# A change to a kernel

A Trainium2 kernel in Tile. Each change is traced through the code before it is run; then its result is given, and at the end why.

## The inputs

From the reference program:

~~~python
D_MODEL = 1024
BATCH = 1
SEQ = 256
DEPTH = 2
GRID_W = 64
CTX_LEN = 256
HEAD_DIM = 64
ROPE_THETA = 10000.0
A_HEADS = 6
A_KV_HEADS = 2
B_CH = 256
CONV_W = 31
C_HEADS = 6
C_KV_HEADS = 2
WINDOW = 128
BLOCK = 128
A_Q = A_HEADS * HEAD_DIM
A_KV = A_KV_HEADS * HEAD_DIM
C_Q = C_HEADS * HEAD_DIM
C_KV = C_KV_HEADS * HEAD_DIM
D_MIX = A_Q + B_CH + C_Q
D_IN = A_Q + 2 * A_KV + 2 * B_CH + C_Q + 2 * C_KV
N_GROUPS = 4
EXPERTS_PER_GROUP = 8
N_EXPERTS = N_GROUPS * EXPERTS_PER_GROUP
TOP_K = 2
D_EXPERT = 512
MOE_CHUNK = 256
N_MOD = 6
EPS = 1e-6
ATTN_SCALE = HEAD_DIM ** -0.5
kernel_name = "hymba_diffusion_hybrid_hmoe"
_drawn_inputs = setup_inputs
def setup_inputs(seed: int = 0) -> dict:
    key = jax.random.key(seed)
    ks = jax.random.split(key, 32)
    f32 = jnp.float32
    def nrm(k, shape, scale):
        return jax.random.normal(k, shape, f32) * scale
    D = D_MODEL
    return {
        "x": nrm(ks[0], (BATCH, SEQ, D), 1.0),
        "c": nrm(ks[1], (BATCH, D), 1.0),
        "ctx": nrm(ks[2], (BATCH, CTX_LEN, D), 1.0),
        "c_ctx": nrm(ks[3], (D,), 1.0),
        "norm1_g": 1.0 + nrm(ks[4], (DEPTH, D), 0.05),
        "norm2_g": 1.0 + nrm(ks[5], (DEPTH, D), 0.05),
        "w_mod": nrm(ks[6], (DEPTH, D, N_MOD * D), 0.5 * D ** -0.5),
        "b_mod": nrm(ks[7], (DEPTH, N_MOD * D), 0.02),
        "w_in": nrm(ks[8], (DEPTH, D, D_IN), D ** -0.5),
        "q_norm_g": 1.0 + nrm(ks[9], (DEPTH, HEAD_DIM), 0.05),
        "k_norm_g": 1.0 + nrm(ks[10], (DEPTH, HEAD_DIM), 0.05),
        "conv_w": nrm(ks[11], (DEPTH, CONV_W, 1, B_CH), CONV_W ** -0.5),
        "conv_b": nrm(ks[12], (DEPTH, B_CH), 0.02),
        "conv_ln_g": 1.0 + nrm(ks[13], (DEPTH, B_CH), 0.05),
        "conv_ln_b": nrm(ks[14], (DEPTH, B_CH), 0.02),
        "sink": nrm(ks[15], (DEPTH, C_HEADS), 0.5),
        "w_out": nrm(ks[16], (DEPTH, D_MIX, D), D_MIX ** -0.5),
        "w_group": nrm(ks[17], (DEPTH, D, N_GROUPS), D ** -0.5),
        "b_group": nrm(ks[18], (DEPTH, N_GROUPS), 0.01),
        "w_expert": nrm(ks[19], (DEPTH, D, N_EXPERTS), D ** -0.5),
        "b_expert": nrm(ks[20], (DEPTH, N_EXPERTS), 0.01),
        "w_gate": nrm(ks[21], (DEPTH, N_EXPERTS, D, D_EXPERT), D ** -0.5),
        "w_up": nrm(ks[22], (DEPTH, N_EXPERTS, D, D_EXPERT), D ** -0.5),
        "w_down": nrm(ks[23], (DEPTH, N_EXPERTS, D_EXPERT, D), D_EXPERT ** -0.5),
        "final_g": 1.0 + nrm(ks[24], (D,), 0.05),
    }
def setup_inputs(seed=0):
    import zlib
    import numpy as np
    out = dict(_drawn_inputs(seed))
    spreads = {}
    factors = {'norm1_g': 4.501,
     'q_norm_g': 8.0,
     'k_norm_g': 8.0,
     'conv_b': 7.155,
     'conv_ln_g': 4.529,
     'conv_ln_b': 8.0,
     'sink': 8.0,
     'b_group': 5.672,
     'b_expert': 5.447}
    for name, (base, spread) in spreads.items():
        noise = np.random.default_rng([zlib.crc32(name.encode()), seed]).standard_normal(out[name].shape)
        drawn = base * np.exp(spread * noise) if base else spread * noise
        out[name] = __import__('jax').numpy.asarray(drawn.astype(out[name].dtype))
    for name, factor in factors.items():
        out[name] = (out[name] * factor).astype(out[name].dtype)
    return out
~~~

## The kernel

This version passes the check below. Parts that the changes do not touch are left out, as marked.

~~~python
from contextlib import ExitStack
import numpy as np
import concourse.bass as bass
import concourse.tile as tile
from concourse import mybir
from concourse.bass import ds
from concourse._compat import with_exitstack
F32 = mybir.dt.float32
F32R = mybir.dt.float32r
BF = mybir.dt.bfloat16
I32 = mybir.dt.int32
AF = mybir.ActivationFunctionType
# ... lines 13 to 16 left out
D = 1024
KC = D // 128
# ... lines 19 to 30 left out
def trunk(ctx: ExitStack, tc: tile.TileContext, t_in, rope, out, cfg):
    nc = tc.nc
    pe, ve, sc, gp, sp = nc.tensor, nc.vector, nc.scalar, nc.gpsimd, nc.sync
    (x_d, c_d, ctx_d, cctx_d, n1_d, n2_d, wmod_d, bmod_d, win_d, qg_d, kg_d, cw_d, cb_d, lg_d, lb_d,
     sink_d, wout_d, wgrp_d, bgrp_d, wexp_d, bexp_d, wgate_d, wup_d, wdown_d, fg_d) = t_in
    ring = ctx.enter_context(tc.tile_pool(name="ring", bufs=1))
    per = ctx.enter_context(tc.tile_pool(name="per", bufs=1))
    sm = ctx.enter_context(tc.tile_pool(name="sm", bufs=2))
    rt = ctx.enter_context(tc.tile_pool(name="rt", bufs=1))
    k4 = ctx.enter_context(tc.tile_pool(name="k4", bufs=cfg["k4"]))
    k2 = {t: ctx.enter_context(tc.tile_pool(name="k2" + t, bufs=n)) for t, n in cfg["k2"].items() if t != "a"}
    ps2 = ctx.enter_context(tc.tile_pool(name="ps2", bufs=2, space=PSUM))
    ps1 = ctx.enter_context(tc.tile_pool(name="ps1", bufs=4, space=PSUM))
# ... lines 44 to 46 left out
    def K2(name, shape=(128, 512), dt=F32, tag="t"):
        t = k2[tag].tile([shape[0], 256 if tag == "m" else 512], dt, tag="k2" + tag, name=name)
        n = int(np.prod(shape[1:]))
        t = t[:, :n]
        if len(shape) == 3:
            t = t.rearrange("p (a b) -> p a b", a=shape[1])
        elif len(shape) == 4:
            t = t.rearrange("p (a b c) -> p a b c", a=shape[1], b=shape[2])
        return t
# ... lines 56 to 58 left out
        return ps1.tile([128, 512], dt, tag="p1", name=name)
    turn = [0]
    def slot(name):
        turn[0] += 1
        return ring.tile([128, 2048], F32, tag=f"ring{turn[0] % cfg['ring']}", name=name)
# ... lines 64 to 78 left out
    def load_rows_two(srcs, name):
        vs = [slot(name).rearrange("p (k f) -> p k f", f=512) for _ in srcs]
# ... lines 81 to 84 left out
    def load_two(srcs, name):
        vs = [slot(name).rearrange("p (k f) -> p k f", f=512) for _ in srcs]
# ... lines 87 to 147 left out
    for i in range(4):
# ... lines 149 to 151 left out
        xtok.append(t)
# ... lines 153 to 176 left out
    def sqrt_table(after):
        sc.activation(sm.tile([128, 1], F32, name="warm"), after[:, 0:1], AF.Sqrt, scale=0.0)
    csil = K2("csil", (16, 128))
    sc.activation(csil, vec0, AF.Silu)
    sqrt_table(ident)
    pv = P1("pv0")
    pe.transpose(pv[:, 0:16], csil, ident[:16, :16])
    scT = per.tile([128, KC, 32], F32, name="scT")
# ... lines 185 to 190 left out
    xT = per.tile([128, KC, 512], F32, name="xT")
    ssq0 = per.tile([128, 4], F32, name="ssq0")
    for i in range(4):
        scr = K4("sqs")
        sc.activation(scr, xtok[i], AF.Square, accum_out=ssq0[:, i:i + 1])
        pt = P2("xt")
        for k in range(KC):
# ... lines 198 to 213 left out
    mod = [per.tile([128, 6, KC, 2], F32, name=f"mod{l}") for l in range(DEPTH)]
    amod = [per.tile([128, 2, KC, 2], F32, name=f"amod{l}") for l in range(DEPTH)]
    pick = ident.rearrange("p (q r) -> p q r", r=32)[:, :, 0:2]
    def mod_load(l, m, c0, nc, load=load_k):
        f = 128 * nc
        nr = (1024 if load is load_k4 else 2048) // f * 128
        ws = [load(wmod_d[l][nr * a:nr * a + nr, 1024 * m + 128 * c0:1024 * m + 128 * c0 + f], "wm") for a in range(D // nr)]
        b = max(nc // 4, 1)
        n, nq = 128 * b, nc // b
        def compute(two=False, eng=gp, between=None, p=None):
# ... lines 224 to 226 left out
            for k in range(KC * nq // 4):
                for q in range(4):
                    kq = k + q // nq * 4
                    c = q % nq * n
                    pe.matmul(p[0][32 * q:32 * q + 32], scT[:, kq, :], ws[128 * kq // nr][:, kq % (nr // 128), c:c + n],
                              start=k == 0, stop=k == KC * nq // 4 - 1)
# ... lines 233 to 257 left out
    def fill(two=False):
        if todo:
            f = mod_load(*todo.pop(0), 0, 8)
            with tc.high_priority(offset=-cfg["fpri"]):
                f(two)
    def finish_mods(l, m):
        while todo and todo[0] <= (l, m):
            fill()
# ... lines 266 to 280 left out
    def modulate(l, r):
# ... lines 282 to 287 left out
        def mul(k):
            if k % 2 == 0:
                hs.append(K4("hT", (128, 2, 512), F32R))
                ls.append(K4("hL", (128, 2, 512), F32R))
# ... lines 292 to 300 left out
        def shift(k):
            t = ts.pop(k)
# ... lines 303 to 314 left out
    class Splits:
        def __init__(self, w, n, chunks=range(KC), ahead=2, tag="w"):
            self.w, self.n, self.todo, self.made, self.tag = w, n, list(chunks), [], tag
            for _ in range(ahead):
                self.more()
        def more(self):
            if self.todo:
                self.made.append(split_w(self.w(self.todo.pop(0)), self.n, "w", self.tag))
        def next(self):
            self.more()
            return self.made.pop(0)
    def cfg_eng(key):
        pool = cfg.get(key, "v")
# ... lines 328 to 367 left out
    def layer(l):
        last = l == DEPTH - 1
        NT = 2 if last else 4
        N = 128 * NT
# ... lines 372 to 376 left out
        wr = rt.tile([128, KC, 64], F32, name="wr")
# ... lines 378 to 384 left out
        def load_kv(j):
            if j % 2 == 0:
                wkv.append(slot("wkv").rearrange("p (k f) -> p k f", f=512))
# ... lines 388 to 391 left out
        def load_u(j):
            wu.append(load_k4(w[256 * j:256 * j + 256, 640:1152], "wU"))
        first = []
        if l > 0:
            early = mod_load(*todo.pop(0), 0, 8)
# ... lines 397 to 406 left out
        k2["a"] = conv_pools.enter_context(tc.tile_pool(name=f"k2a{l}", bufs=cfg["k2"]["a"]))
# ... lines 408 to 411 left out
        def gate(m, pa, pb):
            sg = K2("sg")
            sc.activation(sg[:, :N], pb, AF.Sigmoid)
            ve.tensor_tensor(gpad[:, m, :NS, PAD:PAD + SEQ], pa.rearrange("p (s t) -> p s t", t=SEQ),
                             sg[:, :N].rearrange("p (s t) -> p s t", t=SEQ), op=OP.mult)
# ... lines 417 to 424 left out
        def product_u(pu, k, parts):
            for b in range(2):
                for n, (ww, hh) in enumerate(passes(k, *parts)):
                    pe.matmul(pu[:, b], ww[:, 128 * b:128 * b + 128], hh(k, 0, N), start=k == 0 and n == 0,
                              stop=k == KC - 1 and n == 2)
        if l > 0:
            h_mul(0)
            h_scale(0)
            ws = Splits(wKV, 512)
            trans.close()
            with tc.high_priority(offset=-cfg["fpri"]):
# ... lines 436 to 438 left out
        pk = [P1("pkv") for _ in range(4)]
        muls = list(range(l, KC))
        def mul_to(k):
            while muls and muls[0] <= k:
                h_mul(muls.pop(0))
        cf = cfg["fill"][l]
        cv = cfg["cv"][l]
        def product_kv(k, wh, wl, tiles=range(4)):
            for i in tiles:
                for n, (ww, hh) in enumerate(passes(k, wh, wl)):
                    pe.matmul(pk[i], hh(k, 128 * i, 128), ww, start=k == 0 and n == 0, stop=k == KC - 1 and n == 2)
            if l > 0 and k in cf[0]:
                fill(True)
        order = ExitStack()
        if l == 0:
# ... lines 454 to 473 left out
            for k in range(0, KC, 2):
# ... lines 475 to 477 left out
                if k + 2 < KC:
# ... lines 479 to 487 left out
        else:
            for k in range(KC):
                if k + 1 < KC:
# ... lines 491 to 493 left out
                product_kv(k, *ws.next())
# ... lines 495 to 501 left out
        for i in range(4):
# ... lines 503 to 506 left out
            kns.append(kn)
        todo_steps = []
        ca = K4("ca", (128, 2, 512))
        def tap(m, t):
            a = ca[:, m, :N].rearrange("p (s t) -> p s t", t=SEQ)
# ... lines 512 to 522 left out
        def between(k):
            n = phase[0]
            with tc.manual_schedule(engines={ET.DVE}):
                for _ in range(cfg["st"][l][n][k]):
                    if todo_steps:
                        todo_steps.pop(0)()
                conv(cv[n][k])
            if k in cf[1 + n]:
                fill(n == 2)
        def project_q(g):
            if g == 0:
                t2 = [P2("pq") for _ in range(NS)]
# ... lines 535 to 538 left out
            ws = Splits(wQ, 384)
            for k in range(KC):
                wh, wl = ws.next()
                for i in range(NT):
                    for n, (ww, hh) in enumerate(passes(k, wh, wl)):
                        pe.matmul(pq[i], hh(k, 128 * i, 128), ww, start=k == 0 and n == 0, stop=k == KC - 1 and n == 2)
                between(k)
            return pq
        kH = [K4("kH", (128, 2, 512), F32R) for _ in range(2)]
        kL = [K4("kL", (128, 2, 512), F32R) for _ in range(2)]
# ... lines 549 to 572 left out
        dsts = [[K4("qT", (128, 2, 512), F32R) for _ in range(3)] for _ in range(2)]
# ... lines 574 to 597 left out
        def gated_unit():
            if l == 0:
                pu = P2("pu")
                parts = [split_u(k, 1) for k in range(2)]
                for k in range(KC):
                    if k + 2 < KC:
                        parts.append(split_u(k + 2, 1))
# ... lines 605 to 608 left out
            ws = Splits(load_1024(w[:, 640:1152], "wU"), 512)
            pu = P2("pu")
            pu = [pu[:, o // 2, N * (o % 2):N * (o % 2) + N] for o in range(4)]
            for k in range(KC):
                wh, wl = ws.next()
                for o in range(4):
                    for n, (ww, hh) in enumerate(passes(k, wh, wl)):
                        pe.matmul(pu[o], ww[:, 128 * o:128 * o + 128], hh(k, 0, N), start=k == 0 and n == 0 and o % 2 == 0,
                                  stop=k == KC - 1 and n == 2 and o % 2 == 1)
# ... lines 618 to 620 left out
        def first_queries():
            pqs.append(project_q(0))
            for i in range(NT):
                qn = K2("qn", (128, 6, 64))
                sc.copy(qn, heads_of(pqs[0][i]))
                q0.append(qn)
            todo_steps.extend([query_rstd] + [lambda i=i: query_tile(0, i, phase[0] == 2) for i in range(NT)])
        todo_steps += [key_rstd] + [lambda i=i: key_tile(i, phase[0] == 2) for i in range(4)]
        for f in (gated_unit, first_queries) if cfg["u1"][l] else (first_queries, gated_unit):
            f()
            phase[0] += 1
        pqs.append(project_q(1))
# ... lines 633 to 635 left out
        def conv_norm():
            p = P1("cm")
            for m in range(2):
                pe.matmul(p[:, :N], onesc, ca[:, m, :N], start=m == 0, stop=m == 1)
            sq2 = K2("csq")
            for m in range(2):
                ve.tensor_tensor(ca[:, m, :N], ca[:, m, :N], p[:, :N], op=OP.subtract)
            q = K2("csq1")
            sc.activation(sq2[:, :N], ca[:, 0, :N], AF.Square)
            sc.activation(q[:, :N], ca[:, 1, :N], AF.Square)
            ve.tensor_tensor(sq2[:, :N], sq2[:, :N], q[:, :N], op=OP.add)
            sums.append(sq2)
            r = rstd(sum_squares(NT, "css"), NT, 256, f"cn{NT}")
            pr = P1("cr")
            row_bcast(pr, r, NT)
            for m in range(2):
                ve.tensor_tensor(ca[:, m, :N], ca[:, m, :N], pr[:, :N], op=OP.mult)
                y = K2("cy")
                sc.activation(y[:, :N], ca[:, m, :N], AF.Silu, bias=vb[:, 8 + 2 * l + m:9 + 2 * l + m],
                              scale=vb[:, 4 + 2 * l + m:5 + 2 * l + m])
                sc.copy(cH[:, m, :N], y[:, :N])
                ve.tensor_tensor(cL[:, m, :N], y[:, :N], cH[:, m, :N].bitcast(F32), op=OP.subtract)
            sqrt_table(y)
# ... lines 659 to 725 left out
        for g in range(2):
            for j in range(3):
                for i in range(2 if last else 3):
                    unit(g, j, i)
                    if later:
                        later.pop(0)()
                    n += 1
                    if n in cf[4]:
                        fill()
        conv_norm()
        conv_pools.close()
        def mixed(c):
            if c in (3, 4):
                return cH[:, c - 3, :N], cL[:, c - 3, :N]
            g, j = c // 5, c % 5
            return qT[g](j, 0, N), qT[g](3 + j, 0, N)
        def chunked(a):
            return a.rearrange("t (a p k) -> t a k p", a=2, k=4)
        def bcast_row(m, s, name, of=lambda a: a):
            t = K4(name)
            p = P2(name)
            for k in range(KC):
# ... lines 748 to 752 left out
        def router_bias():
            p = P1("pcb")
            for k in range(KC):
                pe.matmul(p[0:2, :64], mod[l][:, 3, k, :], wr[:, k, :], start=k == 0, stop=k == KC - 1)
# ... lines 757 to 768 left out
        def load_wo(oh):
            t = [slot("wo").rearrange("p (c f) -> p c f", f=512) for _ in range(2)]
# ... lines 771 to 788 left out
        def residual(o, po):
# ... lines 790 to 792 left out
            q = sq_[o] = square(o, N)
            if 0 < o < KC - 2:
                gp.tensor_tensor(sq_[0][:, :N], sq_[0][:, :N], q[:, :N], op=OP.add)
            if o % 2 == 0:
                uT.append(K4("uT", (128, 2, 512)))
# ... lines 798 to 800 left out
        def logits(k):
            for hf in range(2):
                pe.matmul(pl[64 * hf:64 * hf + 64, :nn], wrA[hf % NS][:, k, :], xT[:, k, nn * hf:nn * hf + nn],
                          start=k == 0, stop=k == KC - 1)
# ... lines 805 to 807 left out
        def gate_up(m, a, e, pr):
            return (wgate_d, wup_d)[m][l, 2 * pr + e][512 * a:512 * a + 512].rearrange("(p k) f -> p k f", k=4)
        def down(a, e, pr):
            return wdown_d[l, 2 * pr + e][256 * a:256 * a + 256].rearrange("(k p) d -> p k d", p=128)
        def down_half(h, e, pr):
            return wdown_d[l, 2 * pr + e][:, 512 * h:512 * h + 512].rearrange("(k p) d -> p k d", p=128)
        keys = [(p, m, a, e) for p in range(2) for m in range(3) for a in range(2) for e in range(2)]
        def weights_of(pr, m, a, e):
            return down(a, e, pr) if m == 2 else gate_up(m, a, e, pr)
        def preload():
            key = keys.pop(0)
            pre[key] = load_rows(weights_of(*key), "wp")
        def preload_k4():
            key = keys.pop(0)
# ... lines 822 to 824 left out
            for b in range(2):
                v = K4("wp", (128, n, src.shape[2]))
                sp.dma_start(v, src[:, n * b:n * b + n])
                t.append(v)
            pre[key] = t
        if cfg["xs"]:
            key = keys.pop(cfg["xk"])
# ... lines 832 to 835 left out
        late_mod = mod_load(*todo.pop(0), 0, 8) if todo else None
        for _ in range(cfg["ring"]):
            preload()
        def first_half(cs):
            for c in cs:
                w = split_w(wo[0](c), 512, "w")
                for o in range(4):
                    product(pp2[o // 2][:, o % 2, :N], o, c, w)
        first_half(order[:6])
        cb = router_bias()
        po_ = [P1("pwo") for _ in range(4)]
        for i in range(cfg["wo1"]):
            w = split_w(wo[1](order[i]), 512, "w")
            for o in range(4):
                product(po_[o][:, :N], o, order[i], w)
        first_half(order[6:])
        late = {}
        for c in order[cfg["wo1"]:]:
# ... lines 854 to 860 left out
        for s in range(NS):
            t = K2("wrA", (128, KC, 64))
            gp.tensor_tensor(t, wr, amod[l][:, 1, :, s, None].to_broadcast([128, KC, 64]), op=OP.mult)
            wrA.append(t)
        Brow = []
        for c in order[cfg["wo1"]:4]:
            for o in range(4):
                product(po_[o][:, :N], o, c, late[c])
        for i in range(4):
            residual(i, pp2[i // 2][:, i % 2])
        Brow.append(bcast_row(3, 0, "Brow", chunked))
        pl = P2("pl")[:, 0]
        for o in range(4):
# ... lines 874 to 876 left out
            for i in range(4):
                product(po_[o][:, :N], o, order[4 + i], late[order[4 + i]])
            if o == 0 and NS > 1:
                Brow.append(bcast_row(3, 1, "Brow", chunked))
# ... lines 881 to 895 left out
        hH = [K4("hH", (128, 1024), F32R) for _ in range(NT)]
        hL = [K4("hL", (128, 1024), F32R) for _ in range(NT)]
        def tokens(t):
            p = P2("ht")
            for k in range(KC):
# ... lines 901 to 908 left out
            (ve if t in cfg["hv"] else gp).tensor_tensor(hL[t], h, hH[t].bitcast(F32), op=OP.subtract)
# ... lines 910 to 914 left out
        for _ in range(2):
# ... lines 916 to 920 left out
        tmp = [K2("rt", (128, 4, 4, 32)) for _ in range(2)]
# ... lines 922 to 933 left out
        def own_rows():
            for t in range(2):
                xo.append(K4("xo"))
                p = P2("xot")
                for k in range(KC):
# ... lines 939 to 964 left out
        for _ in range(cfg["pre"][l] - 2):
            preload_k4()
        if last:
            for i in range(cfg["prex"]):
                key = keys.pop(0)
# ... lines 970 to 984 left out
        def keep_warm(n):
            if n:
                p = P1("warm")
                for _ in range(n):
                    pe.matmul(p, identr, hH[0][:, 0:512], start=True, stop=True)
        keep_warm(cfg["kw"][l][0])
# ... lines 991 to 998 left out
        keep_warm(cfg["kw"][l][1])
        def expert_weights():
# ... lines 1001 to 1018 left out
            ve.tensor_tensor(wt, wt, s2, op=OP.add)
            whl = rt.tile([128, 4, 32, 2], F32R, name="whl")[:, :NT]
            ve.tensor_copy(whl[:, :, :, 0], wt)
            ve.tensor_tensor(whl[:, :, :, 1], wt, whl[:, :, :, 0].bitcast(F32), op=OP.subtract)
            cnt = rt.tile([32, 1], F32, name="cnt")
            ve.tensor_copy(cnt, pp[:32, 128:129])
            ppt = P1("ppt")
            for t in range(NT):
                pe.transpose(ppt[:32, 128 * t:128 * t + 128], pos[:, t, :], ident)
            posT = K2("posT", (32, 512), F32R)
            sc.copy(posT[:, :N], ppt[:32, :N])
            return wt, whl, cnt, posT
        def row_adders(YH, YL, oht, new=P1):
            def d_major(o):
                pc = new("pc")
                pe.matmul(pc, YH[:, 128 * o:128 * o + 128], oht, start=True, stop=False)
                pe.matmul(pc, YL[:, 128 * o:128 * o + 128], oht, start=False, stop=True)
                for s in range(2):
                    sl = slice(256 * s, 256 * s + 256)
                    ve.scalar_tensor_tensor(xT[:, o, sl], pc[:, sl], mod[l][:, 5, o, s:s + 1], xT[:, o, sl],
                                            op0=OP.mult, op1=OP.add)
            def t_major(t, hf):
                pc = new("pc")
                o_, sl = oht[:, 128 * t:128 * t + 128], slice(512 * hf, 512 * hf + 512)
                pe.matmul(pc, o_, YH[:, sl], start=True, stop=False)
                pe.matmul(pc, o_, YL[:, sl], start=False, stop=True)
                ve.tensor_tensor(xo[t][:, sl], xo[t][:, sl], pc, op=OP.add)
            if last:
                return [lambda t=t, hf=hf: t_major(t, hf) for hf in range(2) for t in range(2)]
            return [lambda o=o: d_major(o) for o in range(KC)]
        def y_tiles():
            return K4("YH", (128, 1024), F32R), K4("YL", (128, 1024), F32R), K4("Yg") if last else None
        def split_y(py, h, rows, tiles):
            YH, YL, y = tiles
            sl = slice(512 * h, 512 * h + 512)
            py = py[:rows]
            if last:
                ve.tensor_tensor(y[:rows, sl], py, g2r[:rows, sl], op=OP.mult)
                py = y[:rows, sl]
            sc.copy(YH[:rows, sl], py)
            ve.tensor_tensor(YL[:rows, sl], py, YH[:rows, sl].bitcast(F32), op=OP.subtract)
        def quad(qd):
            OH = K4("OH", (128, 4, 4, 64), F32R)
            xg = [K4("xg", (128, KC, 128)) for e in range(2)]
            ws = sm.tile([128, 2], F32, name="ws")
            cur = {}
            def onehot():
                n = NT // 2 if qd == 0 else NT
                for t in range(0, NT, n):
                    ve.tensor_tensor(OH[:, t:t + n], pos[:, t:t + n, 4 * qd:4 * qd + 4, None].to_broadcast([128, n, 4, 64]),
                                     i64[:, None, None, :].to_broadcast([128, n, 4, 64]), op=OP.is_equal)
            def gather(k):
                if k % 2 == 0:
                    cur["p"] = P1("pg")
                p = cur["p"]
                dst = p[:, 256 * (k % 2):256 * (k % 2) + 256]
                for t in range(NT):
                    rhs = OH[:, t].rearrange("p e s -> p (e s)")
                    pe.matmul(dst, hH[t][:, 128 * k:128 * k + 128], rhs, start=t == 0, stop=False)
                    pe.matmul(dst, hL[t][:, 128 * k:128 * k + 128], rhs, start=False, stop=t == NT - 1)
                if k % 2:
                    v = p.rearrange("p (b e s) -> p b e s", b=2, e=2)
                    for e in range(2):
                        sc.copy(xg[e][:, k - 1:k + 1, :], v[:, :, e])
            def weights():
                pw = P1("pw")
                for e in range(2):
                    for t in range(NT):
                        pe.matmul(pw[:, 4 * e:4 * e + 4], OH[:, t, 2 * e:2 * e + 2].rearrange("p e s -> p (e s)"),
                                  whl[:, t, 4 * qd + 2 * e:4 * qd + 2 * e + 2].rearrange("p e s -> p (e s)"),
                                  start=t == 0, stop=t == NT - 1)
                w8 = sm.tile([128, 2, 2, 2], F32, name="w8")
                for e in range(2):
                    ve.tensor_tensor(w8[:, e], pw[:, 4 * e:4 * e + 4].rearrange("p (a b) -> p a b", b=2),
                                     half[:, :, None].to_broadcast([128, 2, 2]), op=OP.mult)
                ve.tensor_reduce(ws, w8.rearrange("p e a b -> p e (a b)"), axis=AX.X, op=OP.add)
            return (xg, ws), [onehot, weights] + [lambda k=k: gather(k) for k in range(KC)]
        def weight(m, a, e, pr):
            t = pre.pop((pr, m, a, e), None) or load_rows(weights_of(pr, m, a, e), "we")
            if not isinstance(t, list):
# ... lines 1099 to 1105 stand in the diff
                    w_ = (load_rows_two([weights_of(pr, m, a, e) for e in range(2)], "we") if final else
                          [weight(m, a, e, pr) for e in range(2)])
                    for k in range(4 * a, 4 * a + 4):
# ... lines 1109 to 1132 stand in the diff
                pb = P1("pb")
                se = sm.tile([32, 2, 64], F32R, name="se")
                gp.tensor_copy(se, ident[:32, 2 * pr:2 * pr + 2, None].to_broadcast([32, 2, 64]))
                pe.matmul(pb[:, :N], se.rearrange("p a b -> p (a b)"), posT[:, :N], start=True, stop=True)
                ve.tensor_scalar(oht[:, :N], pb[:, :N], slotid, None, op0=OP.is_equal)
            def products(py, wd, fs):
                for f in fs:
# ... lines 1140 to 1154 stand in the diff
                        split_y(py, h, 128, tiles)
                finish(1, tiles, oht[:, :N], py)
                return []
            py = P2("py")
            for a in range(2):
                wd = [weight(2, a, e, pr) for e in range(2)]
                for f in range(2 * a, 2 * a + 2):
                    for h in range(2):
# ... lines 1163 to 1172 stand in the diff
            ve.tensor_tensor(full, cnt.to_broadcast([32, 8]), thr, op=OP.is_gt)
            ve.tensor_reduce(nbl, full, axis=AX.X, op=OP.add)
            pe_ = P1("pends")
            pe.matmul(pe_[:, :32], nbl.to_broadcast([32, 128]), upto, start=True, stop=True)
            ends = rt.tile([128, 32], F32, name="ends")
            ve.tensor_copy(ends, pe_[:, :32])
            before = K2("before").rearrange("p (b e) -> p b e", e=32)
            eb = ends[:, None, :].to_broadcast([128, 16, 32])
            ve.tensor_tensor(before, eb, i16[:, :, None].to_broadcast([128, 16, 32]), op=OP.is_le)
            tab = rt.tile([128, 17], F32, name="tab")
            ve.tensor_reduce(tab[:, :16], before, axis=AX.X, op=OP.add)
            ve.tensor_copy(tab[:, 16:17], ends[:, 31:32])
            ve.tensor_tensor(before, before, eb, op=OP.mult)
            off = rt.tile([128, 16], F32, name="off")
            ve.tensor_reduce(off, before, axis=AX.X, op=OP.max)
            ve.tensor_tensor(off, i16, off, op=OP.subtract)
            ve.tensor_scalar(off, off, 1.0, float(CAP), op0=OP.add, op1=OP.mult)
            tabi = rt.tile([128, 17], I32, name="tabi")
            ve.tensor_scalar(tabi, tab, 31.0, None, op0=OP.min)
            return tabi, off
        def overflow_blocks(tabi, off):
            nblk = nc.values_load(tabi[0:1, 16:17], min_val=0, max_val=16)
            sb = {n: K2(n, s, d, "w" if s == (128, 512) else "t") for n, s, d in (
                ("bOH", (128, 4, 64), F32R), ("boht", (64, 512), F32R), ("bx", (128, KC, 64), F32),
                ("bsil", (128, 512), F32), ("bact", (128, 512), F32), ("bactT", (128, 512), F32))}
            sb["y"] = y_tiles()
            sb["w"] = [K4("bw", (128, 2, 512)) for _ in range(2)]
            sb["p"] = [P1("bp") for _ in range(2)]
            sb["p2"] = P2("bp2")
            with tc.If(nblk > 0):
                with tc.For_i(0, nblk, 1) as i:
                    e = nc.values_load(tabi[0:1, ds(i, 1)], min_val=0, max_val=NE - 1)
                    block(i, e, off, sb)
        def block(i, e, off, sb):
            pc = rt.tile([128, 4], F32, name="bpos")[:, :NT]
            ve.tensor_copy(pc[:, :, None], pos[:, :, ds(e, 1)])
            oc = rt.tile([128, 1], F32, name="boff")
            ve.tensor_copy(oc, off[:, ds(i, 1)])
            ve.tensor_scalar(pc, pc, oc, None, op0=OP.subtract)
            wc = rt.tile([128, 4], F32, name="bw")[:, :NT]
            ve.tensor_copy(wc[:, :, None], wt[:, :, ds(e, 1)])
            OHx = sb["bOH"]
            ve.tensor_tensor(OHx[:, :NT], pc[:, :, None].to_broadcast([128, NT, 64]),
                             i64[:, None, :].to_broadcast([128, NT, 64]), op=OP.is_equal)
            OHf = OHx.bitcast(F32)
            p = sb["p"][0]
            for k in range(KC):
                for t in range(NT):
                    dst = p[:, 64 * k:64 * k + 64]
                    pe.matmul(dst, hH[t][:, 128 * k:128 * k + 128], OHx[:, t], start=t == 0, stop=False)
                    pe.matmul(dst, hL[t][:, 128 * k:128 * k + 128], OHx[:, t], start=False, stop=t == NT - 1)
            xg = sb["bx"]
            ve.tensor_copy(xg.rearrange("p k s -> p (k s)"), p)
            p = sb["p"][1]
            for t in range(NT):
                pe.transpose(p[:64, 128 * t:128 * t + 128], OHf[:, t], ident)
            oht = sb["boht"]
            sc.copy(oht[:, :N], p[:64, :N])
            p = sb["p"][0]
            for t in range(NT):
                pe.matmul(p[:64, 0:1], OHf[:, t], wc[:, t:t + 1], start=t == 0, stop=t == NT - 1)
            ws = rt.tile([64, 1], F32, name="bws")
            ve.tensor_copy(ws, p[:64, 0:1])
            p = sb["p2"]
            for m, src in enumerate((wgate_d, wup_d)):
                for k2_ in range(4):
                    w_ = sb["w"][k2_ % 2]
                    rows = src[l, ds(e, 1), 512 * (k2_ // 2):512 * (k2_ // 2) + 512, :].rearrange("o (p k) f -> p (o k) f", k=4)
                    gp.dma_start(w_, rows[:, 2 * (k2_ % 2):2 * (k2_ % 2) + 2])
                    for b in range(2):
                        k = 2 * k2_ + b
                        pe.matmul(p[:64, m, :], xg[:, k, :], w_[:, b, :], start=k == 0, stop=k == KC - 1)
            sil, act, actT = sb["bsil"], sb["bact"], sb["bactT"]
            sc.activation(sil[:64], p[:64, 0], AF.Silu)
            ve.scalar_tensor_tensor(act[:64], p[:64, 1], ws, sil[:64], op0=OP.mult, op1=OP.mult)
            pt = sb["p"][1]
            for f in range(4):
                pe.transpose(pt[:, 64 * f:64 * f + 64], act[:64, 128 * f:128 * f + 128], ident[:64, :64])
            sc.copy(actT[:, :256], pt[:, :256])
            for f in range(4):
                w_ = sb["w"][f % 2]
                gp.dma_start(w_, wdown_d[l, ds(e, 1), 128 * f:128 * f + 128, :].rearrange("o p (h d) -> p (o h) d", h=2))
                for h in range(2):
                    pe.matmul(p[:64, h, :], actT[:, 64 * f:64 * f + 64], w_[:, h, :], start=f == 0, stop=f == 3)
            for h in range(2):
                split_y(p[:, h], h, 64, sb["y"])
            YH, YL = sb["y"][:2]
            turn = [0]
            def new(name):
                turn[0] ^= 1
# ... lines 1263 to 1277 stand in the diff
                adders = row_adders(YH, YL, oht)
                for o in range(4 * h, 4 * h + 4):
                    adders[o]()
                    q = sq_[o] = square(o, N)
                    if o in (1, 2, 3):
                        gp.tensor_tensor(sq_[0], sq_[0], q, op=OP.add)
                if h == 1:
                    p = P1("ss1")
                    for i, o in enumerate((0, 4, 5, 6, 7)):
                        sum_tokens(p, sq_[o], NT, i == 0, i == 4)
                    ss1.append(p[:, :NT])
                return
            if h == 0:
                adders = row_adders(YH, YL, oht)
                for t in range(2):
                    adders[t]()
                    sc.activation(scr[t][:, 0:512], xo[t][:, 0:512], AF.Square, accum_out=ssf[:, t, 0:1])
                    gp.tensor_tensor(xo[t][:, 0:512], xo[t][:, 0:512], fg[:, 0:512], op=OP.mult)
                return
            for q in range(2):
                sl = slice(512 + 256 * q, 768 + 256 * q)
                ve.tensor_tensor(Yg[:, sl], py[:, 256 * q:256 * q + 256], g2r[:, sl], op=OP.mult)
            for q in range(2):
                sl = slice(512 + 256 * q, 768 + 256 * q)
                for t in range(2):
                    pc = P1("pc")
                    pe.matmul(pc[:, :256], oht[:, 128 * t:128 * t + 128].bitcast(F32), Yg[:, sl], start=True, stop=True)
                    ve.tensor_tensor(xo[t][:, sl], xo[t][:, sl], pc[:, :256], op=OP.add)
                    sc.activation(scr[t][:, sl], xo[t][:, sl], AF.Square, accum_out=ssf[:, t, q + 1:q + 2])
            ss = sm.tile([128, 2], F32, name="ssfin")
            ve.tensor_reduce(ss, ssf, axis=AX.X, op=OP.add)
            r = rstd(ss, 2, D, "fin")
            for t in range(2):
                sl = slice(512, 1024)
                ve.scalar_tensor_tensor(scr[t][:, sl], xo[t][:, sl], r[:, t:t + 1], fg[:, sl], op0=OP.mult, op1=OP.mult)
# ... lines 1313 to 1321 stand in the diff
            nxt, steps = quad(qd + 1) if qd < 7 and (qd or cfg["n0"]) else (None, [])
            for e in range(2):
                if qd == 0 and e == 1 and not cfg["n0"]:
                    nxt, steps = quad(1)
# ... lines 1326 to 1345 stand in the diff
            if qd == 5:
                for f in adders:
                    f()
                adders = []
                overflow_blocks(*table[0])
    for l in range(DEPTH):
        layer(l)
_INS = ["x", "c", "ctx", "c_ctx", "norm1_g", "norm2_g", "w_mod", "b_mod", "w_in", "q_norm_g", "k_norm_g", "conv_w",
        "conv_b", "conv_ln_g", "conv_ln_b", "sink", "w_out", "w_group", "b_group", "w_expert", "b_expert", "w_gate",
        "w_up", "w_down", "final_g"]
_CFG = {"g0": 6, "hv": (3,), "fpri": 1000, "kw": ((12, 6), (6, 4)), "prex": 2, "ff": (3, 2), "n0": 0, "wo1": 2,
        "pre": (3, 4), "ring": 8, "k4": 18, "k2": {"w": 6, "t": 7, "m": 1, "a": 2}, "tls": 1, "ha": (), "xs": 1,
        "xk": 23, "u1": (1, 0),
        "cv": (((0, 0, 0, 0, 0, 0, 0, 0), (2, 2, 2, 2, 2, 2, 2, 2), (2, 2, 2, 2, 2, 2, 2, 2)), ((0, 0, 0, 0, 0, 0, 0, 0), (0, 0, 0, 0, 0, 0, 0, 0), (4, 4, 4, 4, 4, 4, 4, 4))),
        "st": (((0, 0, 0, 0, 1, 0, 0, 0), (1, 0, 1, 0, 1, 0, 1, 0), (0, 2, 0, 1, 1, 1, 1, 0)), ((0, 1, 0, 1, 0, 0, 1, 0), (0, 1, 2, 0, 1, 1, 1, 0), (0, 0, 0, 0, 0, 0, 0, 0))),
        "fill": (((), (7,), (2,), (2, 6), (2,)), ((), (0,), (2, 7), (2,), ())), "wl": "vvvvvg"}
def _rope_table():
    n_freq = HD // 4
    t = np.arange(SEQ)
    inv = (10000.0 ** (-np.arange(n_freq, dtype=np.float32) / n_freq)).astype(np.float32)
    ang = np.stack([(t // 64).astype(np.float32)[:, None] * inv, (t % 64).astype(np.float32)[:, None] * inv], 1)
    cos, sin = np.cos(ang), np.sin(ang)
    tab = np.stack([np.stack([cos, cos], 2), np.stack([-sin, sin], 2)], 0).reshape(2, 2, 128, 64)
    return np.ascontiguousarray(tab.transpose(2, 0, 1, 3)).astype(np.float32)
def build(shapes, cfg=None):
    import concourse.bacc as bacc
    nc = bacc.Bacc("TRN2", target_bir_lowering=False, num_devices=1)
    t_in = [nc.dram_tensor(f"in_{n}_dram", shapes[n], F32, kind="ExternalInput").ap() for n in _INS]
    rope = nc.dram_tensor("in_rope_dram", (128, 2, 2, 64), F32, kind="ExternalInput").ap()
    out = nc.dram_tensor("out_0_dram", (1, SEQ, D), F32, kind="ExternalOutput").ap()
    with tile.TileContext(nc, schedule_with_timeline_sim=bool((cfg or _CFG).get("tls"))) as tc:
        trunk(tc, t_in, rope, out, cfg or _CFG)
    return nc
def kernel(**inputs):
    from concourse.bass_utils import run_bass_kernel_spmd
    arrays = {f"in_{n}_dram": np.ascontiguousarray(inputs[n]) for n in _INS}
    nc = build({n: arrays[f"in_{n}_dram"].shape for n in _INS})
    arrays["in_rope_dram"] = _rope_table()
    r = run_bass_kernel_spmd(nc, [arrays], core_ids=[0])
    return r.results[0]["out_0_dram"]
~~~

## The check

Each version is built for the chip and then run in the instruction-level simulator with its race detector on. The run must end, and the outputs must be finite and agree with the reference within bounds. A version can fail by a data race, a semaphore race, a deadlock, NaN or inf, wrong values, a read of memory that it has not written, or a refusal by the build. The simulator fills memory that was never written with NaN and refuses most reads of bytes that still belong to an earlier tile. Tile gives a tile its slot at its first write; tiles of one tag take their slots in the order in which the code first writes them, while other ready work may be reordered; a deadlock over slots is found when the kernel is built.

## Change 1, to the kernel above

~~~diff
--- before.py
+++ after.py
@@ -1099,7 +1099,7 @@
                 return lambda k: t[:, k]
             n = 1 if m == 2 else 2
             return lambda k: t[k // n][:, k % n]
-        def pair(pr, xg, ws, fill, final, finish):
+        def pair(pr, xg, ws, burst, final, finish):
             p = P2("pgu")
             for m in range(2):
                 for a in range(2):
@@ -1109,24 +1109,21 @@
                         for e in range(2):
                             pe.matmul(p[64 * e:64 * e + 64, m, :], xg[:, k, 64 * e:64 * e + 64], w_[e](k % 4),
                                       start=k == 0, stop=k == KC - 1)
-                        if k % 2:
-                            if not final or m == 0:
-                                fill()
-            sil = K2("sil", tag="w")
-            sc.activation(sil, p[:, 0], AF.Silu)
-            if final:
-                sqrt_table(sil)
+                if m == 0:
+                    sil = K2("sil", tag="w")
+                    sc.activation(sil, p[:, 0], AF.Silu)
+                    if final:
+                        sqrt_table(sil)
+                    burst(0)
             act = K2("act", tag="w")
             ve.scalar_tensor_tensor(act, p[:, 1], ws, sil, op0=OP.mult, op1=OP.mult)
-            for _ in range(cfg["ff"][0] if final else 2):
-                fill()
+            burst(1)
             pt = P1("pat")
             for f in range(4):
                 pe.transpose(pt[:, 128 * f:128 * f + 128], act[:, 128 * f:128 * f + 128], ident)
             actT = K2("actT", tag="w")
             sc.copy(actT, pt)
-            for _ in range(cfg["ff"][1] if final else 1):
-                fill()
+            burst(2)
             tiles = y_tiles()
             oht = K2("oht", (128, 512), F32R)
             def slots():
@@ -1140,15 +1137,15 @@
                     for e in range(2):
                         pe.matmul(py[64 * e:64 * e + 64, :], actT[:, 128 * f + 64 * e:128 * f + 64 * e + 64],
                                   wd[e](f), start=f == 0, stop=f == 3)
-                    if f % 2:
-                        fill()
+            slots()
             if final:
-                slots()
                 for h in range(2):
                     py = P2("py")[:, 0]
                     wd = load_rows_two([down_half(h, e, pr) for e in range(2)], "we")
                     products(py, wd, range(2))
-                    if h == 1:
+                    if h == 0:
+                        burst(3)
+                    else:
                         finish(0, tiles, oht[:, :N], py)
                     products(py, wd, range(2, 4))
                     if h == 0 or not last:
@@ -1163,10 +1160,11 @@
                         for e in range(2):
                             pe.matmul(py[64 * e:64 * e + 64, h], actT[:, 128 * f + 64 * e:128 * f + 64 * e + 64],
                                       wd[e](f % 2)[:, 512 * h:512 * h + 512], start=f == 0, stop=f == 3)
-                    fill()
+                if a == 0:
+                    burst(3)
             for h in range(2):
                 split_y(py[:, h], h, 128, tiles)
-            return [slots] + row_adders(tiles[0], tiles[1], oht[:, :N])
+            return row_adders(tiles[0], tiles[1], oht[:, :N])
         def overflow():
             nbl = rt.tile([32, 1], F32, name="nbl")
             full = rt.tile([32, 8], F32, name="full")
@@ -1263,15 +1261,13 @@
                 return sb["p"][turn[0]]
             for f in row_adders(YH[:64], YL[:64], oht[:, :N], new):
                 f()
-        (cur, steps), queue, table = quad(0), [], []
+        (cur, steps), table = quad(0), []
         onehot, weights = steps[:2]
         gathers = steps[2:]
-        ng = cfg["g0"]
-        for f in [onehot] + gathers[:ng]:
+        for f in [onehot] + gathers:
             f()
         wt, whl, cnt, posT = expert_weights()
         rorder.close()
-        queue += [lambda a=a: [f() for f in gathers[a:a + 2]] for a in range(ng, KC, 2)] + [weights]
         def finish(h, tiles, oht, py):
             YH, YL, Yg = tiles
             if not last:
@@ -1313,9 +1309,6 @@
                 sc.activation(scr[t][:, 0:512], xo[t][:, 0:512], AF.Identity, scale=r[:, t:t + 1])
                 for sl in (slice(0, 512), slice(512, 1024)):
                     sp.dma_start(out[0, 128 * t:128 * t + 128, sl], scr[t][:, sl])
-        def step():
-            if queue:
-                queue.pop(0)()
         man = lambda: tc.manual_schedule(engines={ET.PE, ET.DVE, ET.Activation})
         adders = []
         for qd in range(8):
@@ -1326,20 +1319,22 @@
                 if not last and qd == 7 and e == 1:
                     trans.enter_context(tc.manual_schedule(engines={ET.PE, ET.DVE, ET.Activation, ET.Pool}))
                 with man():
-                    n = len(steps) // 2 if qd else cfg["n0"]
+                    n = 6 if qd else 0
                     mine, steps = (steps[:n], steps[n:]) if e == 0 else (steps, [])
+                    at = [adders[:3] if qd or e else [weights], mine[:6], adders[3:5], adders[5:]]
+                    at[3] += mine[6:]
                     if qd == 0 and e == 1:
-                        mine = mine + [lambda: table.append(overflow())]
-                    queue += adders[:5] + mine[:2] + adders[5:7] + mine[2:4] + adders[7:] + mine[4:]
+                        at[2].append(lambda: table.append(overflow()))
+                    def burst(i):
+                        for f in at[i]:
+                            f()
                     final = qd == 7 and e == 1
                     if final and last:
                         fg = K4("fg")
                         bcast_load(fg, fg_d, D)
                         scr = [K4("fs") for _ in range(2)]
                         ssf = sm.tile([128, 2, 3], F32, name="ssf")
-                    adders = pair(2 * qd + e, cur[0][e], cur[1][:, e:e + 1], step, final, finish)
-                    while queue:
-                        step()
+                    adders = pair(2 * qd + e, cur[0][e], cur[1][:, e:e + 1], burst, final, finish)
             cur = nxt
             if qd == 1:
                 extra.close()
~~~

### Trace

1. Hunks in order.
 - `pair(pr, xg, ws, burst, ...)`: `step` is replaced by a burst callback.
 - Gate/up loop: the per-k `fill()` goes. The Silu of `p[:, 0]`, the final `sqrt_table(sil)` and `burst(0)` move to after m == 0. Touches P2 "pgu", K2 "w" `sil`, and P1.
 - `burst(1)` follows `act`, and `burst(2)` follows `actT`.
 - `products`: the fill is dropped. `slots()` now runs in every pair before `py` (P1 "pb", sm "se", K2 `oht`).
 - Final branch: `burst(3)` at h == 0. Ordinary branch: `burst(3)` at a == 0. The return drops `slots`.
 - Before the quads: all eight gathers of quad 0 run before `expert_weights()`, and the queue goes.
 - `step` goes. The `at` lists and `burst` replace the queue and its final drain.

2. Early Silu: does ScalarE read a bank that TensorE is writing? `p = P2("pgu")` is indexed `p[64 * e:64 * e + 64, m, :]` with 512 fp32 per m, which is 2 KiB, one bank. The m = 0 group has its `stop=k == KC - 1` at k = 7 for both e before the Silu. TensorE then writes only `p[:, 1]`, the other bank. The Trainium skill's PSUM page raises collisions per bank × quadrant, and `start=k == 0` of m = 1 clears only its own bank's bits. The matmul-to-Silu dependency is a tracked tile access. Closed by the m index.

3. Is `ws` written before `act` reads it in pair 0? At qd = 0, e = 0, `at = [[weights], [], [], []]`, because `adders[:3] if qd or e else [weights]` takes the else branch. `burst(0)` runs `weights`, whose last line is `ve.tensor_reduce(ws, ...)`. `act` comes after it in VectorE program order, with a tracked dependency. `weights` reads `whl`, assigned by `wt, whl, cnt, posT = expert_weights()` before the loop, and `OH`, written by `onehot`. Closed.

4. Quad 0 gathers: do any need something from `expert_weights()`? `gather(k)` reads `hH`, `hL` and `OH`. Gathers 0 to 5 already ran there, and 6 and 7 read columns 768 to 1023 of the same tiles. They take one more P1 "pg", freed by its two `sc.copy` calls. `xg` is complete before pair 0 reads it at k = 0. Closed.

5. Is every step run exactly once?
 - qd = 0, e = 0: `n = 0`, steps is [], so mine is [].
 - qd = 0, e = 1: `quad(1)` gives 10 steps, all into mine. `mine[:6]` is onehot, weights, g0..g3, and `mine[6:]` is g4..g7 in burst 3. `at[2].append` adds the overflow table to a fresh slice.
 - qd = 3, e = 0: six steps (onehot, weights, g0..g3). e = 1: the other four, g4..g7, all inside `mine[:6]`. Gather pairs never straddle a cut, so `cur["p"]` stays paired.
 - qd = 7: steps is [].
 - Adders, layer 0: 8 entries go 3 + 2 + 3. Layer 1: 4 entries go 3 + 1 + 0.
 `at[3] += mine[6:]` extends a slice copy, not `adders`. Nothing is lost or repeated.

6. Late-bound names: `burst` reads `at` of the enclosing layer, rebound per pair. It is only called inside that pair's `pair(...)`, before the next rebinding. All four bursts are reached on both paths: burst 3 at h == 0 when final, at a == 0 otherwise. Closed.

7. Does the moved `slots()` read finished data? It reads `posT` (written by `sc.copy` in `expert_weights`), `slotid` as before, and `se` written by GpSimd just before the matmul. The new `oht` is written while the previous pair's `oht` still serves `adders[5:]` in burst 3. These are separate tiles of tag k2t. Counting k2t: `posT`, two `oht` and, in pair 1, `before` make 4 of 7. At qd == 5 the adders are flushed first, then `bOH`, `boht` and `bx` join `posT`: 4. Closed.

8. k2w: `sil` is held through burst 0, then `act` and `actT` follow. No step in a burst takes tag w, so at most a few of 6 are live. Closed.

9. K4 slots (18), in case the new order builds a cycle. Layer 0, middle pair: `hH`/`hL` 8, current `xg` 2, next `xg` 2, `OH` 1, previous YH/YL 2, which is 15. The previous Y is last read in burst 3, earlier in code than `split_y` writes the new one. Even with both live the total is 17. In layer 1: h tiles 4, `xo` 2, `g2r` 1, `xg` 4, `OH` 1, Y 3, again 15, and the adders finish in burst 2 before the new Y tiles. The final pair adds `fg` and two `scr` when no next quad exists. The printed K4 preload starts with down rows of pair 0, consumed before `split_y` there and before quad 1's `OH`. Some preload lines are left out (832 to 835, 970 on), so that part of the count is not complete. No cycle appears.

10. PSUM slots in forced order on PE, DVE and Activation: P1 has 4. "pc", "pg", "pw", "pends" and "pb" are each drained by instructions next to them in code. "pat" is drained by `sc.copy(actT, pt)` before `burst(2)`. P2 has 2: "pgu" and "py", and no burst takes P2. TensorE program order therefore never waits on a later release. Open accumulation groups in `py` during burst 3 sit in their own banks, so `first_mm` of "pc" cannot clear them. Closed.

11. `ws` in sm has bufs=2: quad qd+1's is written in burst 1 of e = 0, while quad qd's is still needed by e = 1. That is two live, and quad qd-1's had its last read in the previous quad's e = 1 `act`. Two slots suffice. `se` is read by one matmul each. Closed.

12. Values in the final pairs: layer 0's `finish(0)` adds to `xT` o = 0..3 and squares them. The previous pair's adders for o = 5..7 ran at h == 0 burst 3, the others earlier, so each `xT[:, o]` is complete before its square. In layer 1 all four `xo` adders ran by burst 2, before `finish(0)` takes Squares and multiplies by `fg`. `finish` still receives `tiles`, `oht` and `py`. The final `sqrt_table(sil)` follows the only Silu of that pair, and no later Silu comes in it. Closed.

13. Overflow: `table.append(overflow())` runs in pair 1, and `table[0]` is read at qd == 5. At that point `adders` is `row_adders` alone and its `oht` is already written. After the flush, `adders = []` gives empty slices in quad 6. Closed.

14. No fault found. The riskiest access is the Silu read of `p[:, 0]` beside matmuls into `p[:, 1]`, closed by one bank per m. Next is `weights` in `burst(0)`, closed by its place ahead of `act`. The remaining doubt is K4 slot pressure behind unprinted lines. The forecast is that this version passes.

Verdict before the run: it passes the check (chance of passing: 88 in 100).

### Result

The version passed the check. It also gave the right result on a Trainium2 chip.

## Why change 1 passed

A near version deadlocked:

~~~text
DeadlockException: Deadlock detected!
Tile se_4443 (needed by I-4444, InstTensorCopy from kernel.py::1132) is waiting for a slot of tag 'se' (without tag= or offset=, a tile's tag is its name) of pool 'sm' (bufs=2); all of that tag's slots are held by se_4068, se_4251.
Tile ws_3845 (needed by I-3934, InstTensorReduce from kernel.py::1094) is waiting for a slot of tag 'ws' (without tag= or offset=, a tile's tag is its name) of pool 'sm' (bufs=2); all of that tag's slots are held by ws_3394, ws_3593.
Tile pc_4016 (needed by I-4017, InstMatmult from kernel.py::1034) is waiting for a slot of tag 'p1' of pool 'ps1' (bufs=4); all of that tag's slots are held by pc_3980, pc_3985, pc_4006, pc_4011.
[cut]
~~~

From that version to this one:

~~~diff
--- before.py
+++ after.py
@@ -1138,11 +1138,13 @@
                         pe.matmul(py[64 * e:64 * e + 64, :], actT[:, 128 * f + 64 * e:128 * f + 64 * e + 64],
                                   wd[e](f), start=f == 0, stop=f == 3)
+            slots()
             if final:
-                slots()
                 for h in range(2):
                     py = P2("py")[:, 0]
                     wd = load_rows_two([down_half(h, e, pr) for e in range(2)], "we")
                     products(py, wd, range(2))
-                    if h == 1:
+                    if h == 0:
+                        burst(3)
+                    else:
                         finish(0, tiles, oht[:, :N], py)
                     products(py, wd, range(2, 4))
@@ -1163,5 +1165,5 @@
             for h in range(2):
                 split_y(py[:, h], h, 128, tiles)
-            return [slots] + row_adders(tiles[0], tiles[1], oht[:, :N])
+            return row_adders(tiles[0], tiles[1], oht[:, :N])
         def overflow():
             nbl = rt.tile([32, 1], F32, name="nbl")
@@ -1320,5 +1322,5 @@
                     n = 6 if qd else 0
                     mine, steps = (steps[:n], steps[n:]) if e == 0 else (steps, [])
-                    at = [adders[:4] or [weights], mine[:6], adders[4:6], adders[6:]]
+                    at = [adders[:3] if qd or e else [weights], mine[:6], adders[3:5], adders[5:]]
                     at[3] += mine[6:]
                     if qd == 0 and e == 1:
~~~

The easiest place to break is quad 6. At `qd == 5` the code flushes and sets `adders = []`. The name `weights` is bound once, by `onehot, weights = steps[:2]`, so it is always quad 0's closure. The guard `adders[:3] if qd or e else [weights]` runs it only in the first pair.

The near version had `adders[:4] or [weights]`. The list is empty again at qd = 6, e = 0, so quad 0's `weights` would run a second time and write quad 0's `ws`. That late access keeps quad 0's slot. `ws` has `bufs=2`: quads 0 and 1 fill both (likely ws_3394 and ws_3593), and quad 2's ws_3845 waits at I-3934, the `ve.tensor_reduce(ws, ...)`.

The rest likely follows. DVE and PE are in manual order, so the blocked reduce stops later DVE reads that drain P1. Four `pc` tiles then hold `ps1`, and pc_4016 waits. The `se` matmuls on PE stall too, while Pool's copies run ahead to se_4443.

The rule is that a slot is held until the tile's last access in code, and first writes of a tag keep code order. The message shows the slots, and the code gives the second call.

The trace in hindsight. The forecast was right. Steps 3, 11 and 13 decide it: `weights` runs once in pair 0, two `ws` are live, and the first pair of quad 6 gets empty adder slices. The trace never joined them to say that the guard stops a stale `weights` from running again.

Step 7 is false: "posT, two oht and, in pair 1, before make 4 of 7". `overflow()` runs in `burst(2)`, ahead of the current `oht`'s first write, and `before` is last read there on DVE, so the peak is 3.

Step 9 rested on left-out lines for the preloaded K4 tiles. The pass settles that doubt in the checker, and the chip run gave the right result.

To carry over. When a fallback such as `x or [f]` picks work for a loop's first trip, check every later trip where `x` is empty again. If `f` closes over an old tile, that trip extends the tile's life and must be counted against its tag's slots.
